# A change to a kernel

A Trainium2 kernel in Tile. Each change is traced through the code before it is run; then its result is given, and at the end why.

## The inputs

From the reference program:

~~~python
D_MODEL = 1024
BATCH = 1
SEQ = 1024
DEPTH = 1
DEC_BATCH = 1
DEC_SEQ = 32
PAST_LEN = 1024
CHUNK = 64
N_HEADS = 8
HEAD_DIM = 64
D_ATTN = N_HEADS * HEAD_DIM
D_CONV = D_MODEL // 2
CONV_WIDTH = 31
D_FF = ((8 * D_MODEL // 3 + 255) // 256) * 256
Q_BLOCK = 128
RMS_EPS = 1e-6
LN_EPS = 1e-5
NEG = -1e30
D_IN = 2 * D_CONV + 3 * D_ATTN + N_HEADS + 2 * D_MODEL
kernel_name = "hybrid_conformer_fox_stream_step"
_drawn_inputs = setup_inputs
def setup_inputs(seed: int = 0) -> dict:
    key = jax.random.key(seed)
    ks = jax.random.split(key, 24)
    L = DEPTH
    def nrm(k, shape, scale):
        return jax.random.normal(k, shape, jnp.float32) * scale
    return {
        "x_prompt": nrm(ks[0], (BATCH, SEQ, D_MODEL), 1.0),
        "x_sample": nrm(ks[1], (DEC_BATCH, DEC_SEQ, D_MODEL), 1.0),
        "cache_k": nrm(ks[2], (L, DEC_BATCH, PAST_LEN, N_HEADS, HEAD_DIM), 1.0),
        "cache_v": nrm(ks[3], (L, DEC_BATCH, PAST_LEN, N_HEADS, HEAD_DIM), 1.0),
        "cache_logf": jax.nn.log_sigmoid(nrm(ks[4], (L, DEC_BATCH, PAST_LEN, N_HEADS), 1.0) + 3.0),
        "state_conv": nrm(ks[5], (L, DEC_BATCH, CONV_WIDTH - 1, D_CONV), 1.0),
        "norm_mix_g": 1.0 + nrm(ks[6], (L, D_MODEL), 0.02),
        "w_in": nrm(ks[7], (L, D_MODEL, D_IN), D_MODEL ** -0.5),
        "b_f": jax.random.uniform(ks[8], (L, N_HEADS), jnp.float32, 1.0, 5.0),
        "w_dw": nrm(ks[9], (L, CONV_WIDTH, D_CONV), CONV_WIDTH ** -0.5),
        "b_dw": nrm(ks[10], (L, D_CONV), 0.02),
        "ln_g": 1.0 + nrm(ks[11], (L, D_CONV), 0.02),
        "ln_b": nrm(ks[12], (L, D_CONV), 0.02),
        "w_conv_pw": nrm(ks[13], (L, D_CONV, D_MODEL), D_CONV ** -0.5),
        "w_attn_o": nrm(ks[14], (L, D_ATTN, D_MODEL), D_ATTN ** -0.5),
        "w_out": nrm(ks[15], (L, D_MODEL, D_MODEL), D_MODEL ** -0.5),
        "norm_ffn_g": 1.0 + nrm(ks[16], (L, D_MODEL), 0.02),
        "w_gate": nrm(ks[17], (L, D_MODEL, D_FF), D_MODEL ** -0.5),
        "w_up": nrm(ks[18], (L, D_MODEL, D_FF), D_MODEL ** -0.5),
        "w_down": nrm(ks[19], (L, D_FF, D_MODEL), D_FF ** -0.5),
        "final_norm_g": 1.0 + nrm(ks[20], (D_MODEL,), 0.02),
    }
def setup_inputs(seed=0):
    import zlib
    import numpy as np
    out = dict(_drawn_inputs(seed))
    spreads = {}
    factors = {'cache_logf': 3.483,
     'b_dw': 4.112,
     'ln_g': 6.708,
     'ln_b': 8.0,
     'norm_ffn_g': 4.089,
     'final_norm_g': 2.942}
    for name, (base, spread) in spreads.items():
        noise = np.random.default_rng([zlib.crc32(name.encode()), seed]).standard_normal(out[name].shape)
        drawn = base * np.exp(spread * noise) if base else spread * noise
        out[name] = __import__('jax').numpy.asarray(drawn.astype(out[name].dtype))
    for name, factor in factors.items():
        out[name] = (out[name] * factor).astype(out[name].dtype)
    return out
~~~

## The kernel

This version passes the check below. Parts that the changes do not touch are left out, as marked.

~~~python
from collections import deque
from contextlib import ExitStack
import concourse.bass as bass
import concourse.tile as tile
from concourse import mybir
from concourse.masks import make_identity
F32 = mybir.dt.float32
FR = mybir.dt.float32r
AF = mybir.ActivationFunctionType
ALU = mybir.AluOpType
PSUM = bass.MemoryType.PSUM
DRAM = bass.MemoryType.DRAM
P = 128
NP = 1024
NS = 32
T = NP + NS
NCH = 3
CH = T // NCH
TT = (128, 128, 96)
KD = 8
H = 8
DC = 512
NFF = 22
W_Q, W_K, W_V, W_F, W_GC, W_GA = 1024, 1536, 2048, 2560, 2568, 3592
HIST = 30
FF_PARTS = (4, 5, 5, 5, 3)
CW = 264
# ... lines 28 to 39 left out
ROW_RATE, OUT_RATE = 0.45, 0.8
LAG = 4
SIG = 13
WARM = 20
A_SUMS = {1: ((0, 0), (1, 1), ALU.add), 2: ((1, 0), (1, 1), ALU.add), 3: ((0, 0),), 4: ((1, 1),),
          5: ((0, 0), (0, 1), ALU.add), 6: ((1, 0), (0, 0), ALU.subtract), 7: ((0, 1), (1, 1), ALU.subtract)}
B_SUMS = {1: ((0, 0), (1, 1), ALU.add), 2: ((0, 0),), 3: ((0, 1), (1, 1), ALU.subtract),
          4: ((1, 0), (0, 0), ALU.subtract), 5: ((1, 1),), 6: ((0, 0), (0, 1), ALU.add), 7: ((1, 0), (1, 1), ALU.add)}
# ... lines 48 to 54 stand in the diff
def f32(ap):
    return ap.bitcast(F32)
class Plan:
    def __init__(self, slack):
        self.pe = self.act = self.dve = 0.0
        self.s_free, self.t_free = 0.0, [0.0, 0.0]
        self.slack = slack
    def on_pe(self, t):
# ... lines 63 to 76 left out
class Thread:
    def __init__(self, gen):
        self.gen, self.at, self.alive = gen, 0.0, True
    def run(self, now):
        if not self.alive or (self.at is not None and self.at > now):
            return False
        try:
            before = self.at
            self.at = next(self.gen)
            return not (before is None and self.at is None)
# ... lines 87 to 89 left out
class Stream:
# ... lines 91 to 93 left out
    def step(self):
# ... lines 95 to 102 left out
    def tick(self):
        self.credit += self.rate
        while self.alive and self.credit >= 1.0:
            self.credit -= 1.0
            self.step()
class Builder:
    def __init__(self, ctx, tc, I, O):
        self.tc, self.nc, self.I, self.O = tc, tc.nc, I, O
        pool = lambda **kw: ctx.enter_context(tc.tile_pool(**kw))
        self.const = pool(name="const", bufs=1)
        self.sp = pool(name="small", bufs=4)
        self.dram = pool(name="scratch", bufs=1, space=DRAM)
        self.rawp = pool(name="raws", bufs=2, side="right")
# ... lines 116 to 124 stand in the diff
        self.po = pool(name="pso", bufs=1, space=PSUM)
        self.n = 0
        self.streams = []
        self.tasks = deque()
        self.clock = 0
        self.plan = Plan(SLACK)
        self.threads = []
    def name(self, s):
        self.n += 1
        return f"{s}{self.n}"
    def U(self, shape, dt=F32, s="u"):
        return self.up.tile([P] + list(shape), dt, tag="u", name=self.name(s))
    def C(self, dt=F32, s="c"):
        return self.cp.tile([P, CH], dt, tag="c", name=self.name(s))
    def raw_tile(self, k):
        return self.rawp.tile([P, KD, P], F32, tag="raw", name=self.name("raw"))[:, 0:k, :]
    def w_tile(self, s, k):
        return self.wtp.tile([P, KD, P], FR, tag="w", name=self.name(s))[:, 0:k, :]
# ... lines 143 to 146 left out
    def K1(self, shape, s):
        return self.const2.tile([P] + shape[1:], F32, tag=s, name=s)
# ... lines 149 to 156 left out
    def tick(self):
        self.clock += 1
        self.plan.on_pe(0.6)
        if self.tasks and self.tasks[0][0] <= self.clock:
            self.tasks.popleft()[1]()
# ... lines 162 to 168 left out
    def drain_threads(self):
        while self.threads:
            self.run_threads()
            known = [t.at for t in self.threads if t.at is not None]
            if self.threads:
                self.plan.pe = max(self.plan.pe + 0.1, min(known, default=0.0))
    def task(self, fn, delay=2):
        self.tasks.append((self.clock + delay, fn))
    def drain_tasks(self):
        while self.tasks:
            self.tasks.popleft()[1]()
    def drain_one(self, s):
        while s.alive:
            s.step()
# ... lines 183 to 185 left out
    def split(self, src, hi, lo, lo_engine=None, hi_engine=None):
        nc = self.nc
        if hi_engine is None:
            nc.scalar.copy(hi, src)
        else:
            hi_engine.tensor_copy(hi, src)
        (lo_engine or nc.gpsimd).tensor_tensor(lo, src, f32(hi), ALU.subtract)
# ... lines 193 to 218 left out
    def constant_loads(self):
        self.col, at = {}, 0
        for nm, n in (("norm_mix_g", 8), ("norm_ffn_g", 8), ("ln_g", 4), ("ln_b", 4), ("b_dw", 4)):
            self.col[nm] = at, n
            at += n
        self.nrows = at
        self.rows = {}
        self.row_load("norm_mix_g", self.nc.scalar)
    def row_load(self, nm, engine):
        n = self.col[nm][1]
        self.rows[nm] = self.C(s="row")[:, 0:P]
        engine.dma_start(self.rows[nm][0:n], self.I[nm].rearrange("o (k p) -> (o k) p", p=P))
    def late_loads(self):
        nc, I = self.nc, self.I
        for nm in list(self.col)[1:]:
            self.row_load(nm, nc.sync)
        self.dwr = self.U([DC], s="dwr")
        nc.sync.dma_start(self.dwr[0:31], I["w_dw"][0])
        self.st = self.U([DC], s="st")
        nc.sync.dma_start(self.st[0:HIST], I["state_conv"][0, 0])
        self.bf = self.S([P, H])
        nc.sync.dma_start(self.bf, I["b_f"].to_broadcast([P, H]))
        self.wfr = self.U([KD, H], s="wfr")
        nc.sync.dma_start(self.wfr, I["w_in"][0].rearrange("(k p) n -> p k n", p=P)[:, :, W_F:W_F + H])
        self.lf = self.U([17, H], s="lf")
        nc.sync.dma_start(self.lf[:, 8:16, :], I["cache_logf"][0, 0].rearrange("(t p) h -> p t h", p=P))
    def constants(self):
        nc, I = self.nc, self.I
# ... lines 247 to 261 left out
        for _ in range(WARM):
            self.transpose(t[:, 0:P], self.ident, P)
    def vectors(self, names):
        nc = self.nc
        t = self.pst()
        for nm in names:
            o, n = self.col[nm]
            self.transpose(t[:, o:o + n], self.rows.pop(nm)[0:n], n)
        o, e = self.col[names[0]][0], sum(self.col[names[-1]])
        nc.vector.tensor_copy(self.vec[:, o:e], t[:, o:e])
    def late_constants(self):
        nc = self.nc
        self.vectors(list(self.col)[1:])
        self.lnb2 = self.K([P, 4], "lnb2")
        at = self.col["ln_b"][0]
        nc.vector.tensor_scalar(self.lnb2, self.vec[:, at:at + 4], 0.5, None, op0=ALU.mult)
# ... lines 278 to 289 left out
        wf = self.wf = self.U([KD, 2 * H], FR, "wf")
        nc.scalar.copy(wf[:, :, 0:H], self.wfr)
# ... lines 292 to 296 left out
    def jobs(self):
        I = self.I
        w_in = I["w_in"][0].rearrange("(k p) n -> p k n", p=P)
        L = []
        win = lambda o: L.append((w_in[:, :, o:o + P], KD))
# ... lines 302 to 305 left out
        gates = [(s, j) for s in range(2) for j in range(8)]
        self.early, self.late = gates[:16 - LATE], gates[16 - LATE:]
        gate = lambda s, j: win((W_GC, W_GA)[s] + P * j)
        for s, j in self.early:
            gate(s, j)
        for p in range(4):
            win(W_V + P * p)
            win(W_Q + P * p)
# ... lines 314 to 323 stand in the diff
    def w_load(self, i, unit=False):
        if i < len(self.L) and i not in self.raw:
            src, k = self.L[i]
            r = self.U([k, P], s="raw") if unit else self.raw_tile(k)
            self.nc.sync.dma_start(r, src)
            self.raw[i] = r
    def w_split(self, i, unit=False, lo_engine=None, hi_engine=None):
        if i >= len(self.L) or i in self.w:
            return
        self.w_load(i)
        k = self.L[i][1]
        if unit:
            hi, lo = self.U([k, P], FR, "whi"), self.U([k, P], FR, "wlo")
        else:
            hi, lo = self.w_tile("whi", k), self.w_tile("wlo", k)
        with self.tc.high_priority(300):
            self.split(self.raw[i], hi, lo, lo_engine or self.w_engine, hi_engine)
        self.plan.on_act(self.plan.pe, 1.0)
        self.w[i] = (hi, lo)
    def products(self, ps, w, rhs, c, ks, n=CH, cols=None):
        nc = self.nc
        hi, lo = w
        m, total = 0, 3 * len(ks)
        for k in ks:
            xh, xl = rhs(k, c)
            for a, b in ((hi, xh), (hi, xl), (lo, xh)):
                lhs = a[:, k, :] if cols is None else a[:, cols, :]
# ... lines 351 to 354 left out
    def dense(self, rhs, evac, unit_next=False):
        i = self.at
        self.at += 1
# ... lines 358 to 361 left out
        for c in range(NCH):
            ps = self.psd()
            self.products(ps, self.w[i], rhs, c, range(self.L[i][1]))
            evac(c, ps[:, :CH])
        del self.w[i], self.raw[i]
    def dense_group(self, n, rhs, evacs, before=lambda c: None):
        i0 = self.at
        self.at += n
        ks = range(self.L[i0][1])
# ... lines 371 to 380 left out
        for i in range(i0, i0 + n):
            del self.w[i], self.raw[i]
    def load_x(self, c, after=lambda r: None):
        nc, I = self.nc, self.I
        tiles = []
        for r, n in enumerate(TT):
            t0 = CH * c + P * r
            x = self.U([NP], s="x")
            e = min(t0 + n, NP)
            nc.sync.dma_start(x[0:e - t0], I["x_prompt"][0, t0:e])
            if e < t0 + n:
                nc.sync.dma_start(x[e - t0:n], I["x_sample"][0])
            tiles.append(x)
            after(r)
        return tiles
    def x_stats(self, c, xs):
# ... lines 397 to 399 left out
        for r, n in enumerate(TT):
            junk = self.U([NP], s="junk")
# ... lines 402 to 411 left out
        for r, n in enumerate(TT):
# ... lines 413 to 415 left out
        for r, n in enumerate(TT):
# ... lines 417 to 426 left out
    def x_transposed(self, c, k, xs, t=None):
        t = t or self.x_bank(k)
        for r, n in enumerate(TT):
            self.transpose(t[:, P * r:P * r + n], xs[r][:n, P * k:P * k + P], n)
        return t[:, :CH]
    def x_feature(self, c, k, xs):
# ... lines 433 to 435 left out
        raw = self.C(s="xT")
        nc.scalar.copy(raw, t)
        nc.sync.dma_start(self.xT[k, :, CH * c:CH * c + CH], raw)
        yield
        yield from self.normed(c, k, raw, nc.vector if k % 2 == 0 else nc.gpsimd)
    def normed(self, c, k, x, lo_engine):
        xf = self.C(s="xf")
        self.nc.vector.scalar_tensor_tensor(xf, x, self.g("norm_mix_g", k), self.rbc[c], op0=ALU.mult, op1=ALU.mult)
        hi, lo = self.C(FR, "xh"), self.C(FR, "xl")
        self.nc.scalar.copy(hi, xf)
# ... lines 446 to 448 left out
    def x_scaled(self, c, k, xs, t):
        nc = self.nc
        if callable(t):
            t = self.x_transposed(c, k, xs, t())
        yield
        hi, lo = self.C(FR, "xh"), self.C(FR, "xl")
        g = self.g("norm_mix_g", k)
        nc.scalar.activation(hi, t, AF.Copy, scale=g)
        raw = self.C(s="xT")
        nc.scalar.copy(raw, t)
        nc.vector.scalar_tensor_tensor(lo, raw, g, f32(hi), op0=ALU.mult, op1=ALU.subtract)
        self.xn[k, c] = (hi, lo)
        nc.sync.dma_start(self.xT[k, :, CH * c:CH * c + CH], raw)
    def first_products(self, xs):
# ... lines 463 to 466 left out
        def products(i, k):
            hi, lo = self.w[i]
            xh, xl = self.xn[k, 0]
            for m, (a, b) in enumerate(((hi, xh), (lo, xh), (hi, xl))):
                nc.tensor.matmul(ps[i][:, :CH], a[:, k, :], b, start=(k + m == 0), stop=(k == 7 and m == 2))
        def step(c, n=1):
            for _ in range(n):
                next(stats[c], None)
        step(0)
        for i in range(2):
            self.w[i] = self.U([KD, P], FR, "whi"), self.U([KD, P], FR, "wlo")
        def split_half(i, s, *engines):
            self.split(*(x[:, 4 * s:4 * s + 4, :] for x in (self.raw[i],) + self.w[i]), *engines)
        split_half(0, 0, nc.vector)
        self.vectors(["norm_mix_g"])
        ts = [self.x_bank(k) for k in range(4)]
        for r, n in enumerate(TT):
            for k in range(4):
                self.transpose(ts[k][:, P * r:P * r + n], xs[0][r][:n, P * k:P * k + P], n)
            if r == 1:
                step(0)
        for k in range(4):
            features[k] = self.x_scaled(0, k, xs[0], ts[k][:, :CH])
            next(features[k])
        for k in range(4, KD):
            features[k] = self.x_scaled(0, k, xs[0], lambda k=k: self.psd() if k == 4 else self.x_bank(k - 5))
        next(features[4])
        for k in range(KD):
# ... lines 495 to 501 left out
            if k + 5 < KD:
# ... lines 503 to 505 left out
        step(0)
        self.w_split(2, True, nc.gpsimd)
        step(0)
        step(1)
        step(0)
        step(1, 2)
# ... lines 512 to 577 left out
    def prep(self, c, xs):
        for _ in self.stats[c]:
            yield
        todo = [self.x_feature(c, k, xs) for k in range(KD)]
        for k in range(KD + 3):
            for i in (k, k - 1, k - 2, k - 3):
                if 0 <= i < KD:
                    next(todo[i], None)
            if c == 1 and k in (0, 1, 3, 6):
                next(self.stats[2])
            yield
# ... lines 589 to 619 left out
        for src, dst in ((lambda t: self.cut[:, t, :], self.O["conv_prompt"]),
                         (lambda t: self.cus[:, t, NS:], self.O["conv_sample"])):
# ... lines 622 to 628 left out
    def sample_conv(self):
        nc = self.nc
        acc = self.accs = self.C(s="accs")[:, 0:P].rearrange("p (t n) -> p t n", n=NS)
        for t in range(4):
            x = self.U([31, NS], s="taps")
            at = self.cus[:, t, :]
# ... lines 635 to 657 left out
        self.accs = None
        self.cu = None
    def norm_conv(self):
        nc, acc, plan = self.nc, self.acc, self.plan
        self.acc = None
        cs = lambda c: slice(CH * c, CH * c + CH)
# ... lines 664 to 673 left out
        for c in range(NCH):
            yield max(plan.ready(e), plan.t_next())
            ps, at = summed(a, c)
# ... lines 677 to 690 left out
        for c in range(NCH):
            yield max(plan.ready(e), plan.t_next())
            ps, at = summed(a, c)
# ... lines 694 to 730 left out
    def forget_products(self):
        nc, I = self.nc, self.I
# ... lines 733 to 745 left out
    def forget(self):
# ... lines 747 to 753 left out
        ws = self.U([9, 16 + 4 * H], s="ws")
# ... lines 755 to 768 left out
        s2 = a
# ... lines 770 to 779 left out
        for _ in range(3):
# ... lines 781 to 809 left out
    def evac_v(self, p, c, ps):
# ... lines 811 to 819 left out
        def part(s):
# ... lines 821 to 823 left out
            ts = slice(4 * s, 4 * s + 4)
            nc.scalar.copy(vt[:, ts, :], t.rearrange("p (a b) -> p a b", b=P))
            for hh in range(2):
                src = vt[:, ts, 64 * hh:64 * hh + 64]
# ... lines 828 to 838 left out
    def evac_k(self, p, c, ps):
# ... lines 840 to 845 left out
        cs = slice(CH * c, CH * c + n)
# ... lines 847 to 877 left out
        hi, lo = self.C(FR, "qh"), self.C(FR, "ql")
        nc.scalar.activation(hi, ps, AF.Copy, scale=-0.125)
# ... lines 880 to 886 left out
    def q_load(self, p, hh, half):
        q = self.U([2, 512], FR, "q")
        src = self.qd[p, :, 64 * hh:64 * hh + 64, 512 * half:512 * half + 512].rearrange("a p n -> p a n")
# ... lines 890 to 892 left out
    def attention(self):
# ... lines 894 to 897 left out
        def prep(n):
            p, hh, g = items[n]
            h = 2 * p + hh
            if g == 0:
                ckb[p, hh] = self.U([NP], s="ckb")
                nc.sync.dma_start(ckb[p, hh], self.cT[0, h:h + 1, 0:NP].to_broadcast([P, NP]))
            if g % 2 == 0:
                qt[p, hh, g // 2] = self.q_load(p, hh, g // 2)
# ... lines 906 to 965 left out
        def finish(n, o):
# ... lines 967 to 973 left out
            if (hh, g) == (1, 3):
                nc.sync.dma_start(self.od[p, :, 0:NP], osb.pop(p))
                self.k.pop(p)
                self.v.pop(p)
# ... lines 978 to 980 left out
        def score_thread():
            for n in range(N):
# ... lines 983 to 985 left out
                for i in (n, n + 1):
                    if i < N and i not in loaded and self.ready.get(items[i][0]):
                        prep(i)
# ... lines 989 to 1002 left out
        def transpose_thread():
            for n in range(N):
# ... lines 1005 to 1018 left out
                lt.pop((n, 0)), lt.pop((n, 1)), crel.pop(n)
                done["t"] += 1
        def value_thread():
            for n in range(N):
# ... lines 1023 to 1025 left out
                for j in range(g + 1):
# ... lines 1027 to 1029 left out
                    values(n, j, pts.pop((n, j)), o)
# ... lines 1031 to 1040 left out
    def sample_attention(self, u):
        nc, I = self.nc, self.I
        cols = slice(256 * u, 256 * u + 256)
        ck = I["cache_k"][0, 0].rearrange("t h d -> t (h d)").rearrange("(a p) c -> p a c", p=P)[:, :, cols]
        cv = I["cache_v"][0, 0].rearrange("t h d -> t (h d)").rearrange("(a p) c -> p a c", p=P)[:, :, cols]
        kr, vr = [], []
        for i in range(2):
            kr.append(self.U([8, P], s="kr"))
# ... lines 1049 to 1056 left out
        for i in range(4):
            r = slice(32 * i, 32 * i + 32)
            nc.gpsimd.affine_select(l[r, NP:T], l[r, NP:T], pattern=[[-1, NS]], compare_op=ALU.is_ge, fill=BIG, base=0,
# ... lines 1060 to 1064 left out
        for i in range(2):
            kT.append(self.U([NP], s="kT"))
            for s in range(2):
# ... lines 1068 to 1071 left out
                nc.scalar.copy(kT[i][:, 512 * s:512 * s + 512], t)
                plan.t_used(plan.on_act(plan.on_pe(0.44), 0.5))
            vr.append(self.U([8, P], s="vr"))
# ... lines 1075 to 1078 left out
        s2 = self.pst()
        for i in range(2):
            r = slice(64 * i, 64 * i + 64)
# ... lines 1082 to 1085 left out
            nc.tensor.matmul(s2[r, 0:NS], q, self.ksf[:, 2 * u + i, :], start=True, stop=True)
        m1, m2, z = self.S([P, 1]), self.S([P, 1]), self.S([P, 1])
        nc.vector.tensor_tensor_reduce(l[:, 0:NP], s, l[:, 0:NP], 1.0, 3e38, ALU.add, ALU.min, m1)
        nc.vector.tensor_tensor_reduce(l[:, NP:T], s2[:, 0:NS], l[:, NP:T], 1.0, m1, ALU.add, ALU.min, m2)
# ... lines 1090 to 1096 left out
        for a in range(2):
# ... lines 1098 to 1101 left out
            nc.scalar.copy(pT[:, 4 * a:4 * a + 4, :], t.rearrange("p (a b) -> p a b", b=P))
# ... lines 1103 to 1106 left out
        self.transpose(t[0:NS, 0:P], l[:, NP:T], P)
        nc.scalar.copy(pT2[0:NS], t[0:NS, 0:P])
        plan.t_used(plan.on_act(plan.on_pe(0.1), 0.3))
        yield max(plan.ready(max(plan.t_free)), vr_at)
        for i in range(2):
# ... lines 1112 to 1114 left out
            r = slice(64 * i, 64 * i + 64)
# ... lines 1116 to 1118 left out
            for hh in range(2):
                b = slice(64 * hh, 64 * hh + 64)
# ... lines 1121 to 1127 left out
    def gates(self, blocks):
        nc = self.nc
        for s, j in blocks:
            def evac(c, ps):
                x = self.C(s="gate")
                if (s, j) in self.late:
                    nc.scalar.copy(x, ps)
                else:
                    nc.scalar.activation(x, ps, AF.Sigmoid)
                nc.sync.dma_start(self.gd[s, j, :, CH * c:CH * c + CH], x)
                if (s, j) == self.late[-3] and c < 2:
                    g = self.U([T], s="g")
                    nc.sync.dma_start(g, self.gd[0, c])
                    self.loaded[c] = [g[:, CH * i:CH * i + CH] for i in range(NCH)]
                if (s, j) == self.late[-1]:
                    self.conv_operand(c)
            self.dense(self.rx, evac)
    def gate_load(self, s, j, c):
        x = self.C(s="gate")
        self.nc.sync.dma_start(x, self.gd[s, j, :, CH * c:CH * c + CH])
        return x
    def conv_operand(self, c):
        nc = self.nc
        for k in range(KD):
            del self.xn[k, c]
        for t in range(4):
            self.cc[t, c] = self.C(FR, "cch"), self.C(FR, "ccl")
            for i, x in enumerate(self.cc[t, c]):
                nc.sync.dma_start(f32(x), self.ccd[t, i, :, CH * c:CH * c + CH])
    def mixers(self, region):
        nc = self.nc
        rc = lambda k, c: self.cc[k, c]
        loaded = self.loaded
        def gated(j):
            for i in (j, j + 1):
                if i < 8 and i not in loaded:
                    loaded[i] = [self.gate_load(0, i, c) for c in range(NCH)]
# ... lines 1165 to 1171 stand in the diff
            self.dense(rc, gated(j))
        self.cc.clear()
        self.drain_threads()
        region.close()
    def pools(self):
        self.phase.close()
        self.phase = ExitStack()
        return lambda **kw: self.phase.enter_context(self.tc.tile_pool(reuse_waits="tile", **kw))
    def tokens_in_pairs(self):
        pool = self.pools()
        self.pa, self.pb = pool(name="first", bufs=N_A), pool(name="second", bufs=N_B)
        self.tp = pool(name="passing", bufs=N_D)
        self.wx = pool(name="weights2", bufs=N_WX)
        self.rawx = pool(name="raws2", bufs=2)
        self.sums = pool(name="sums", bufs=2)
        self.pd = pool(name="psd2", bufs=7, space=PSUM)
        self.pt = pool(name="pst2", bufs=1, space=PSUM)
        I = self.I
# ... lines 1190 to 1198 stand in the diff
    def Q(self, pool, dt=F32, s="q"):
        return pool.tile([P, 4, CW], dt, tag="q", name=self.name(s))
    def D(self, s="d"):
        return self.tp.tile([P, 2, CW], F32, tag="d", name=self.name(s))
    def start_queue(self, queue, slots):
        self.queue, self.slots, self.raws, self.taken, self.begun = queue, slots, {}, 0, 0
    def fetch(self, ahead):
        while self.begun < min(self.taken + ahead, len(self.queue)):
            i, src = self.begun, self.queue[self.begun]
            k = src.shape[1]
            r = self.raw_in_turn(i % self.slots if i >= 4 else 0, k)
            self.nc.sync.dma_start(r, src)
            self.raws[i] = r
            self.begun += 1
    def raw_in_turn(self, i, k):
        if i < 2:
            return self.raw_tile(k)
        return self.rawx.tile([P, KD, P], F32, tag="raw", name=self.name("rawx"))[:, 0:k, :]
    def take(self):
        self.fetch(1)
        r = self.raws.pop(self.taken)
        self.taken += 1
        return r
    def block(self, later=False):
        r = self.take()
        k = r.shape[1]
        if k <= 4:
            t = self.w_tile("whl", KD)
            hi, lo = t[:, 0:k, :], t[:, 4:4 + k, :]
        else:
            hi, lo = self.w_tile("whi", k), self.w_tile("wlo", k)
        self.nc.scalar.copy(hi, r)
        low = lambda engine: engine.tensor_tensor(lo, r, f32(hi), ALU.subtract)
        if later:
            return (hi, lo), low
        low(self.nc.gpsimd)
        return hi, lo
    def block_products(self, ps, w, rhs, n):
        hi, lo = w
        m, total = 0, 3 * hi.shape[1]
        for k in range(hi.shape[1]):
            xh, xl = rhs(k)
            for a, b in ((hi, xh), (hi, xl), (lo, xh)):
                self.nc.tensor.matmul(ps[:, :n], a[:, k, :], b, start=(m == 0), stop=(m == total - 1))
                m += 1
    def attn_out(self):
# ... lines 1245 to 1258 stand in the diff
            x = o.pop(0)
            if c == 3:
# ... lines 1261 to 1268 stand in the diff
            self.block_products(ps, w, lambda k: (oh[c][0][:, k, :], oh[c][1][:, k, :]), CW)
            nc.vector.tensor_mul(g[:, c, :], ps[:, :CW], g[:, c, :])
        def sums(j, g, m, p):
            if j % 2 == 0:
                mx[p, j // 2] = self.Q(self.pb, FR, "mh"), self.Q(self.pb, FR, "ml")
            cs = slice(2 * p, 2 * p + 2)
            x = g[:, cs, :]
            nc.vector.tensor_add(x, x, m[:, cs, :])
            b = 2 * (j % 2)
            hi, lo = (t[:, b:b + 2, :] for t in mx[p, j // 2])
            nc.scalar.copy(hi, x)
            lows.append(lambda: nc.vector.tensor_tensor(lo, x, f32(hi), ALU.subtract))
        def low():
            while lows:
# ... lines 1283 to 1294 stand in the diff
                products(j, ws[j], gm[j][0], c)
                if c % 2:
                    sums(j, *gm[j], c // 2)
            low()
            if c < 2:
                split_o(c + 2)
            if c == 2:
                nxt = loads(3)
                self.fetch(3)
                w = self.block()
        ws, gm = None, None
        for j in range(3, 8):
            (g, m), wj = nxt, w
# ... lines 1308 to 1316 stand in the diff
                    sums(j, g, m, c // 2)
            g = m = None
        low()
        self.mx = mx
        return w
    def out_proj(self, w):
        nc = self.nc
        xts, accs = [], []
        work = None
        self.z = [{}, {}]
        def xt_load(p, j):
            xts.append(self.D("xt"))
            o = 2 * CW * p
            nc.sync.dma_start(xts[-1].rearrange("p c n -> p (c n)"), self.xT[j, :, o:o + 2 * CW])
        def sum_squares():
            if len(accs) == 2:
                x = accs.pop()
                nc.vector.tensor_add(accs[0], accs[0], x)
# ... lines 1335 to 1345 stand in the diff
            if n + 1 < len(order):
                xt_load(*order[n + 1])
            wj, xt = w, xts.pop(0)
            w, low = self.block(True) if n + 1 < len(order) else (None, None)
            sq = self.D("sq")
            for c in range(2):
                if j % 4 == 0:
                    h[j // 4, c] = self.Q((self.pa, self.pb)[p], s="h")
                ps = self.psd()
                self.block_products(ps, wj, lambda k: (x[:, 2 * (k % 2) + c, :] for x in self.mx[p, k // 2]), CW)
                x = h[j // 4, c][:, j % 4, :]
                nc.vector.tensor_add(x, ps[:, :CW], xt[:, c, :])
                o = CW * (2 * p + c)
                nc.sync.dma_start(self.hd[j, :, o:o + CW], x)
                nc.scalar.activation(sq[:, c, :], x, AF.Square)
                if c == 0:
# ... lines 1362 to 1372 stand in the diff
            if j == 7:
                for k in range(4):
# ... lines 1375 to 1384 stand in the diff
        for c, t in enumerate((self.pst(), self.psd())):
            nc.tensor.matmul(t[:, :CW], self.ones, acc[:, c, :], start=True, stop=True)
            nc.scalar.activation(r[:, c, :], t[:, :CW], AF.Ln, bias=self.eps_rms, scale=1.0 / 1024)
            nc.scalar.activation(a[:, c, :], t[:, :CW], AF.Identity, bias=self.eps_rms, scale=1.0 / 1024)
        acc = None
        nc.scalar.activation(r, r, AF.Exp, scale=-0.5)
        nc.vector.scalar_tensor_tensor(a, a, -0.5, r, op0=ALU.mult, op1=ALU.mult)
# ... lines 1392 to 1395 left out
        left = {q: sum(q in B_SUMS[i] for i in order) for q in h}
        normed = set()
        low = None
        pool = (self.pa, self.pb)[p]
        for i in order:
# ... lines 1401 to 1409 left out
            if len(normed) == 4:
                r = None
            x = h[terms[0]]
            if len(terms) > 1:
                x = self.Q(self.pb, s="sum")
                nc.vector.tensor_tensor(x, h[terms[0]], h[terms[1]], terms[2])
            for q in terms[:2]:
# ... lines 1417 to 1427 stand in the diff
        self.low_part(p, pool, *low)
    def low_part(self, p, pool, i, x, hi):
# ... lines 1430 to 1435 stand in the diff
        def prep(steps):
            for step in steps.split():
                at = int(step[1])
                i = ORDER[at]
                terms = A_SUMS[i]
                a = [r[b][:, 4 * h:4 * h + 4, :] for b, h in terms[:2]]
                if step[0] == "s":
                    if len(terms) > 1:
# ... lines 1444 to 1454 stand in the diff
    def seven_products(self, w, p, between):
        nc = self.nc
        banks = {}
        t, s, y = self.D("t"), self.D("t"), self.D("y")
        t1, t2, t5 = t[:, 0, :], t[:, 1, :], s[:, 0, :]
        y0, y1 = y[:, 0, :], y[:, 1, :]
        copies = {1: t1, 5: t5, 2: t2}
        add = lambda out, a, b, op=ALU.add: nc.vector.tensor_tensor(out, a, b, op)
        for i in ORDER:
            b = BANK[i]
            first = b not in banks
            if first:
                banks[b] = self.psd()[:, :CW]
            hi, lo = w[i]
            zh, zl = self.z[p][i]
            for k in range(4):
                for m, (x, z) in enumerate(((hi, zh), (hi, zl), (lo, zh))):
                    nc.tensor.matmul(banks[b], x[:, k, :], z[:, k, :], start=first and k == m == 0,
                                     stop=i not in copies and k == 3 and m == 2, skip_group_check=True)
            between()
            if i in copies:
                nc.scalar.copy(copies[i], banks[b])
# ... lines 1477 to 1490 left out
                nc.vector.tensor_mul(y0, banks["c"], y0)
        return y
    def unit_load(self, f):
        out = []
        for i, src in enumerate(self.units[f]):
            r = self.raw_in_turn(2 * self.turn + i, KD)
            self.nc.sync.dma_start(r, src)
# ... lines 1498 to 1515 stand in the diff
                    nonlocal w, step
                    if prep and step in steps:
                        w = prep(steps[step])
                    step += 1
                    if n < 2 and p == 0 and n + step > 2:
                        for _ in range(1 + (n + step > 3)):
                            next(work, None)
                if n == p == 1:
                    for _ in work:
                        pass
                y = self.seven_products(cur, p, between)
                o = 2 * CW * p
                queue = nc.scalar if n == NFF else nc.sync
                queue.dma_start(self.hidd[f, :, o:o + 2 * CW], y.rearrange("p c n -> p (c n)"))
                y = None
            if n + 3 < len(order):
                raws.append(self.unit_load(order[n + 3]))
            cur = prep = None
        self.z = w = None
    def ffn_down(self, region):
        nc = self.nc
        pool = self.pools()
        first = pool(name="hidden", bufs=3 * FF_PARTS[0])
        self.up = pool(name="units2", bufs=34 - 3 * FF_PARTS[0])
        self.pd = pool(name="psd3", bufs=4, space=PSUM)
        self.pS = pool(name="pss3", bufs=1, space=PSUM)
        self.pt = pool(name="pst3", bufs=2, space=PSUM)
        wd = self.I["w_down"][0].rearrange("(k p) n -> p k n", p=P)
# ... lines 1544 to 1551 left out
        self.fetch(2)
        w = self.block()
        def hidden(f0, part):
            nf = FF_PARTS[part]
            pool = self.up if part % 2 else first
            new = lambda pool, dt, s: pool.tile([P, T], dt, tag="u", name=self.name(s))
            out = [(new(pool, FR, "hh"), new(pool, FR, "hl")) for _ in range(nf)]
            xs = [new(self.up if part else first, F32, "hid") for _ in range(nf)]
            chunks = [slice(CH * c, CH * c + CH) for c in range(NCH)]
            for cs in chunks if f0 == 1 else (slice(0, T),):
                for f, x in enumerate(xs):
                    nc.sync.dma_start(x[:, cs], self.hidd[(f0 + f) % NFF, :, cs])
            for cs in chunks:
                for x, (hi, lo) in zip(xs, out):
                    self.split(x[:, cs], hi[:, cs], lo[:, cs], nc.vector)
            return out
        hid = hidden(f0, 0)
        for part, nf in enumerate(FF_PARTS):
# ... lines 1570 to 1575 left out
            for j in range(KD):
                if part == 0:
                    h = self.U([T], s="h")
                    nc.sync.dma_start(h, self.hd[j])
                    self.h.append(h)
                h, wj = self.h[j], w
                self.fetch(2)
                if j < KD - 1 or part + 2 < len(FF_PARTS):
                    w = self.block()
# ... lines 1585 to 1592 left out
    def last_part(self, nf, rh):
        nc, I = self.nc, self.I
        ws = []
        for f in range(nf):
            r = self.take()
            hi, lo = self.U([KD, P], FR, "whi"), self.U([KD, P], FR, "wlo")
            self.split(r, hi, lo)
            ws.append((hi, lo))
        self.gf = self.U([NP], s="gf")
        nc.sync.dma_start(self.gf, I["final_norm_g"].rearrange("(o n) -> o n", o=1).to_broadcast([P, NP]))
        self.npair = 0
        ht = []
        for c in range(NCH - 1):
            for j in range(KD):
                ps = self.psd()
                m = 0
                for f in range(nf):
                    xh, xl = rh(f, c)
                    hi, lo = ws[f]
# ... lines 1612 to 1618 left out
            if c == 0:
                self.streams.append(Stream(self.residual_rows(ht), ROW_RATE))
            self.streams.append(Stream(self.output(c), OUT_RATE))
# ... lines 1622 to 1624 left out
        for r, n in enumerate(TT):
# ... lines 1626 to 1629 left out
            for s, (a, e) in enumerate(parts):
                ps = self.psd()
                cols = slice(a, e)
                m = 0
                for f in range(nf):
                    xh, xl = (x[:, P * r:P * r + n] for x in rh(f, c))
                    hi, lo = (x.rearrange("p k n -> p (k n)")[:, cols] for x in ws[f])
# ... lines 1637 to 1641 left out
                nc.vector.tensor_add(h[:n, cols], ps[:n, :e - a], h[:n, cols])
                nc.scalar.activation(y[:n, cols], h[:n, cols], AF.Square, accum_out=ss[:n, s:s + 1])
                nc.gpsimd.tensor_tensor(h[:n, cols], h[:n, cols], self.gf[:n, cols], ALU.mult)
# ... lines 1645 to 1647 left out
    def row_tile(self):
        return self.U([NP], s="y")
    def row_psum(self):
        self.npair += 1
        if self.npair % 2:
            ps = self.pss()
            return ps[:, 0:512], ps[:, 512:NP]
        return self.pst(), self.pst()
    def transpose_rows(self, c, r, n, ps):
        o = CH * c + P * r
        for k in range(KD):
# ... lines 1659 to 1661 left out
    def residual_rows(self, ht):
        for r, n in enumerate(TT):
# ... lines 1664 to 1666 left out
            for s in range(2):
                self.nc.scalar.copy(h[:n, 512 * s:512 * s + 512], ps[s][:n])
            ht.append(h)
            yield
    def output(self, c):
        nc = self.nc
        yield
        for r, n in enumerate(TT):
# ... lines 1675 to 1682 left out
    def write_rows(self, c, r, x, ss, y):
# ... lines 1684 to 1696 left out
        if c < NCH - 1:
            nc.vector.tensor_mul(rstd[:n], rstd[:n], q[:n])
            for s in range(2):
                cols = slice(512 * s, 512 * s + 512)
                nc.vector.scalar_tensor_tensor(y[:n, cols], x[s][:n], rstd[:n], self.gf[:n, cols], op0=ALU.mult,
                                               op1=ALU.mult)
        elif r + 1 < len(TT):
# ... lines 1704 to 1707 left out
        e = min(t0 + n, NP)
# ... lines 1709 to 1711 left out
    def build(self):
# ... lines 1713 to 1718 left out
        self.w_engine = nc.gpsimd
        D = lambda shape, s: self.dram.tile(shape, F32, name=s)
        self.xT = D([KD, P, T], "xT")
        self.qd = D([4, 2, P, NP], "qd")
        self.cT = D([2, H, T], "cT")
        self.od = D([4, P, NP], "od")
        self.ccd = D([4, 2, P, T], "ccd")
# ... lines 1726 to 1731 stand in the diff
        self.ksout = tok("k_sample")
        self.jobs()
        self.constant_loads()
        with self.tc.manual_schedule(engines={mybir.EngineType.SP}):
            r0 = self.raw[0] = self.raw_tile(KD)
            half = lambda s: nc.sync.dma_start(r0[:, 4 * s:4 * s + 4, :], self.L[0][0][:, 4 * s:4 * s + 4, :])
            xs = {0: self.load_x(0, lambda r: r == 0 and half(0))}
# ... lines 1739 to 1753 left out
        for i in range(4):
            del self.w[i], self.raw[i]
        self.at = 4
# ... lines 1757 to 1759 left out
        self.streams.append(cv)
# ... lines 1761 to 1766 left out
        self.gates(self.early)
        self.forget_products()
        self.streams.append(Stream(self.forget(), FORGET_RATE))
# ... lines 1770 to 1783 left out
        self.gates(self.late)
# ... lines 1785 to 1794 left out
_INS = ["x_prompt", "x_sample", "cache_k", "cache_v", "cache_logf", "state_conv", "norm_mix_g", "w_in", "b_f", "w_dw",
        "b_dw", "ln_g", "ln_b", "w_conv_pw", "w_attn_o", "w_out", "norm_ffn_g", "w_gate", "w_up", "w_down",
# ... lines 1797 to 1801 left out
def kernel(**inputs):
# ... lines 1803 to 1806 left out
    arrays, I, O = {}, {}, {}
    for name in _INS:
        a = _np.ascontiguousarray(inputs[name])
        arrays[f"in_{name}"] = a
        I[name] = nc.dram_tensor(f"in_{name}", a.shape, F32, kind="ExternalInput").ap()
    for name, shape in _OUTS:
        O[name] = nc.dram_tensor(f"out_{name}", shape, F32, kind="ExternalOutput").ap()
    with tile.TileContext(nc) as tc, ExitStack() as ctx:
        Builder(ctx, tc, I, O).build()
    r = _run(nc, [arrays], core_ids=[0])
    return tuple(r.results[0][f"out_{name}"] for name, _ in _OUTS)
~~~

## The check

Each version is built for the chip and then run in the instruction-level simulator with its race detector on. The run must end, and the outputs must be finite and agree with the reference within bounds. A version can fail by a data race, a semaphore race, a deadlock, NaN or inf, wrong values, a read of memory that it has not written, or a refusal by the build. The simulator fills memory that was never written with NaN and refuses most reads of bytes that still belong to an earlier tile. Tile gives a tile its slot at its first write; tiles of one tag take their slots in the order in which the code first writes them, while other ready work may be reordered; a deadlock over slots is found when the kernel is built. The race detector takes semaphore waits and drains, with what follows from them, as order. Queue order serves between TensorE's matmuls and transposes, except in the row-tile case below; on another engine it does not order a compute instruction's write after an earlier compute instruction's read, whatever the distance. It also counts as data races, when nothing orders them, two engines on one PSUM bank and 32-partition quadrant, reads included; two matmuls from different row tiles of one tiling mode into one bank and quadrant; and two Pool instructions in which different Q7 cores both read or both write the same 16 partitions, the cores being counted from each operand's start partition. A wait on an engine's compute instruction covers its earlier compute instructions. Most reads of SBUF or PSUM bytes last written under another tensor's name are refused, padding included.

## Change 1, to the kernel above

~~~diff
--- before.py
+++ after.py
@@ -48,7 +48,6 @@
 ORDER = (1, 5, 2, 6, 7, 3, 4)
 EARLY = (1, 5, 7, 4, 3, 2, 6)
 STEPS = {0: "s0", 1: "p0", 2: "s3", 3: "p3", 4: "s4", 5: "p4", 8: "s1", 9: "s2 p1", 10: "p2", 11: "p5", 13: "p6"}
-STEPS_0 = {0: "s0", 1: "s1 p0", 2: "s2 p1", 3: "s3 p2", 4: "s4 p3", 5: "p4 p5", 6: "p6"}
 STEPS_1 = {7: "s0", 8: "s3 p0", 9: "s4 p3", 10: "s1 p4", 11: "s2 p1", 12: "p2 p5", 13: "p6"}
 FIRST = {1: "s0", 2: "s1 p0", 3: "s2 p1", 4: "s3 p2", 5: "s4 p3", 6: "p4", 7: "p5 p6"}
 BANK = {1: "a", 5: "b", 2: "c", 6: "d", 7: "a", 3: "b", 4: "c"}
@@ -116,9 +115,9 @@
         self.wtp = pool(name="weights", bufs=4, side="right")
         self.phase = ExitStack()
         pool = lambda **kw: self.phase.enter_context(tc.tile_pool(**kw))
-        self.const2 = pool(name="const2", bufs=1)
         self.up = pool(name="units", bufs=N_U)
         self.cp = pool(name="chunks", bufs=N_C)
+        self.const2 = pool(name="const2", bufs=1)
         self.pd = pool(name="psd", bufs=3, space=PSUM)
         self.pS = pool(name="pss", bufs=1, space=PSUM)
         self.pt = pool(name="pst", bufs=2, space=PSUM)
@@ -314,10 +313,12 @@
             win(W_K + P * p)
         for s, j in self.late:
             gate(s, j)
-        for w in (I["w_conv_pw"][0], I["w_attn_o"][0]):
-            w = w.rearrange("(k p) n -> p k n", p=P)
-            for j in range(8):
-                L.append((w[:, :, P * j:P * j + P], 4))
+        w = I["w_conv_pw"][0].rearrange("(k p) n -> p k n", p=P)
+        for j in range(8):
+            L.append((w[:, :, P * j:P * j + P], 4))
+        w = self.wo = I["w_attn_o"][0].rearrange("(k p) n -> p k n", p=P)
+        for j in range(2):
+            L.append((w[:, :, P * j:P * j + P], 4))
         self.L = L
         self.raw, self.w = {}, {}
         self.at = 0
@@ -1165,7 +1166,7 @@
             x = loaded.pop(j)
             def evac(c, ps):
                 nc.vector.tensor_mul(x[c], ps, x[c])
-                (nc.sync if j < 7 else nc.gpsimd).dma_start(self.md[j, :, CH * c:CH * c + CH], x[c])
+                (nc.sync if j < 5 else nc.gpsimd).dma_start(self.md[j, :, CH * c:CH * c + CH], x[c])
             return evac
         self.dense_group(2, rc, (gated(0), gated(1)))
         for j in range(2, 8):
@@ -1190,9 +1191,9 @@
         rows = lambda w: w.rearrange("(k p) n -> p k n", p=P)
         cols = lambda w, j: w[:, :, P * j:P * j + P]
         n = len(self.L)
-        self.start_queue([x for x, _ in self.L[-8:]] + [cols(rows(I["w_out"][0]), j) for _ in range(2) for j in range(8)], 4)
+        self.start_queue([cols(self.wo, j) for j in range(8)] + [cols(rows(I["w_out"][0]), j) for _ in range(2) for j in range(8)], 4)
         for i in range(2):
-            self.raws[i] = self.raw.pop(n - 8 + i)
+            self.raws[i] = self.raw.pop(n - 2 + i)
         self.begun = 2
         wg, wu = rows(I["w_gate"][0]), rows(I["w_up"][0])
         self.units = [(cols(wg, f), cols(wu, f)) for f in range(NFF)]
@@ -1245,14 +1246,31 @@
         nc = self.nc
         late = set(self.late)
         o = []
-        for c in range(4):
+        def load_o(c):
             o.append(self.Q(self.pa, s="o"))
             e = min(CW, NP - CW * c)
             nc.sync.dma_start(o[c][:, :, 0:e], self.od[:, :, CW * c:CW * c + e].rearrange("a p n -> p a n"))
+        def gates(j):
+            return [self.Q(self.pb if j < 3 else self.pa, s="gate") for _ in range(2)]
+        def load(x, src, p=None):
+            cs = slice(0, 4) if p is None else slice(2 * p, 2 * p + 2)
+            ts = slice(CW * cs.start, CW * cs.stop)
+            nc.sync.dma_start(x[:, cs, :].rearrange("p c n -> p (c n)"), src[:, ts])
+        gm = [gates(j) for j in range(3)]
+        load_o(0)
+        load_o(1)
+        for p in range(2):
+            for j in range(3):
+                load(gm[j][0], self.gd[1, j], p)
+            if p == 0:
+                load_o(2)
+                load_o(3)
+            for j in range(3):
+                load(gm[j][1], self.md[j], p)
         def loads(j):
-            out = [self.Q(pool, s="gate") for pool in (self.pa, self.pb if j < 3 else self.pa)]
+            out = gates(j)
             for x, src in zip(out, (self.gd[1, j], self.md[j])):
-                nc.sync.dma_start(x.rearrange("p c n -> p (c n)"), src)
+                load(x, src)
             return out
         oh, mx, lows = {}, {}, []
         def split_o(c):
@@ -1261,8 +1279,9 @@
                 nc.vector.tensor_copy(x[:, :, NP - CW * c:CW], self.os)
             oh[c] = self.Q(self.pa, FR, "oh"), self.Q(self.pa, FR, "ol")
             self.split(x, *oh[c], nc.vector)
-        def gate(j, g):
+        def gate(j, g, p=None):
             if (1, j) in late:
+                g = g if p is None else g[:, 2 * p:2 * p + 2, :]
                 nc.scalar.activation(g, g, AF.Sigmoid)
         def products(j, w, g, c):
             ps = self.psd()
@@ -1283,12 +1302,12 @@
                 lows.pop(0)()
         split_o(0)
         ws = [self.block() for _ in range(2)]
-        gm = [loads(j) for j in range(3)]
+        self.fetch(2)
         split_o(1)
-        self.fetch(2)
-        for j in range(3):
-            gate(j, gm[j][0])
         for c in range(4):
+            if c % 2 == 0:
+                for j in range(3):
+                    gate(j, gm[j][0], c // 2)
             for j in range(3):
                 if j == 2 and c == 0:
                     ws.append(self.block())
@@ -1308,9 +1327,11 @@
             gate(j, g)
             self.fetch(3)
             nxt = loads(j + 1) if j < 7 else None
-            w = self.block()
+            w, wlow = self.block(True) if j == 7 else (self.block(), None)
             for c in range(4):
                 products(j, wj, g, c)
+                if c == 0 and wlow:
+                    wlow(nc.vector)
                 if c % 2 == 0:
                     low()
                 else:
@@ -1335,11 +1356,21 @@
         order = [(p, j) for p in range(2) for j in range(8)]
         xt_load(0, 0)
         nc.scalar.preload_act_table_set("natural_log_exp_and_others")
-        first = [self.Q(self.pa, s="raw").rearrange("p c n -> p (c n)")[:, 0:NP].rearrange("p (k n) -> p k n", n=P)
-                 for _ in range(2)]
-        for r, src in zip(first, self.units[0]):
-            nc.sync.dma_start(r, src)
-        prep = self.unit_weights(first, nc.vector, [self.wx] * 7)
+        def tile(dt, s):
+            return self.Q(self.pa, dt, s).rearrange("p c n -> p (c n)")[:, 0:NP].rearrange("p (k n) -> p k n", n=P)
+        preps = []
+        for f in range(2):
+            r = [tile(F32, "raw") for _ in range(2)]
+            for x, src in zip(r, self.units[f]):
+                nc.sync.dma_start(x, src)
+            preps.append(self.unit_weights(r, nc.vector, tile if f else [self.wx] * 7))
+            r = x = None
+        def store(steps):
+            out = preps[1](steps)
+            for i in list(out):
+                hi, lo = out.pop(i)
+                for a, x in enumerate((hi, lo)):
+                    nc.sync.dma_start(self.w1d[ORDER.index(i), :, 4 * a:4 * a + 4, :], f32(x))
         h = {}
         for n, (p, j) in enumerate(order):
             self.fetch(3)
@@ -1362,11 +1393,13 @@
                     if low:
                         low(nc.vector)
                     sum_squares()
+                    if n in FIRST:
+                        preps[0](FIRST[n])
                     if n == 8:
                         work = self.pair_operand(0, h0, accs.pop(), EARLY)
                         h0 = None
                 elif n in FIRST:
-                    prep(FIRST[n])
+                    store(FIRST[n])
                 for _ in range((c if n == 8 else 1 + c) if work else 0):
                     next(work, None)
             accs.append(sq)
@@ -1375,10 +1408,13 @@
                     del self.mx[p, k]
                 if p == 0:
                     h0, h = h, {}
+            if n == 14:
+                self.turn = 0
+                self.third = self.unit_load(2)
         sum_squares()
         for _ in work:
             pass
-        self.unit, self.work = prep(""), self.pair_operand(1, h, accs.pop(), ORDER)
+        self.unit, self.work = preps[0](""), self.pair_operand(1, h, accs.pop(), ORDER)
     def pair_operand(self, p, h, acc, order):
         nc = self.nc
         a, r = self.D("na"), self.D("nr")
@@ -1417,11 +1453,11 @@
                 left[q] -= 1
                 if left[q] == 0:
                     del h[q]
-            hi = self.Q(pool, FR, "zh")
-            nc.scalar.copy(hi, x)
             yield
             if low:
                 self.low_part(p, pool, *low)
+            hi = self.Q(pool, FR, "zh")
+            nc.scalar.copy(hi, x)
             low = i, x, hi
             x = None
             yield
@@ -1430,6 +1466,8 @@
         lo = self.Q(pool, FR, "zl")
         self.nc.vector.tensor_tensor(lo, x, f32(hi), ALU.subtract)
         self.z[p][i] = hi, lo
+    def wx_tile(self, pool):
+        return pool.tile([P, KD, P], FR, tag="w", name=self.name("whl"))
     def unit_weights(self, r, lo_engine, pools):
         nc = self.nc
         out, sums = {}, {}
@@ -1444,11 +1482,11 @@
                         sums[i] = self.sums.tile([P, 4, P], F32, tag="s", name=self.name("ws"))
                         nc.vector.tensor_tensor(sums[i], a[0], a[1], terms[2])
                 else:
-                    t = pools[at].tile([P, KD, P], FR, tag="w", name=self.name("whl"))
+                    t = pools(FR, "whl") if callable(pools) else self.wx_tile(pools[at])
                     out[i] = t[:, 0:4, :], t[:, 4:8, :]
                     self.split(sums.pop(i, a[0]), *out[i], lo_engine)
                 a = None
-                if len(out) == 7:
+                if step == "p6":
                     r.clear()
             return out
         return prep
@@ -1498,18 +1536,26 @@
             out.append(r)
         self.turn = 1 - self.turn
         return out
+    def second_unit(self):
+        out = {}
+        for at, i in enumerate(ORDER):
+            t = self.wx_tile(self.wtp if at < 3 else self.wx)
+            self.nc.sync.dma_start(f32(t), self.w1d[at])
+            out[i] = t[:, 0:4, :], t[:, 4:8, :]
+        return out
     def ffn_up(self):
         nc = self.nc
         order = list(range(NFF)) + [0]
-        self.turn = 0
-        raws = deque([self.unit_load(order[1]), self.unit_load(order[2])])
+        raws = deque([self.third])
         w, work = self.unit, self.work
-        self.unit = self.work = None
+        self.third = self.unit = self.work = None
         for n, f in enumerate(order):
             cur, prep = w, None
-            if raws:
-                prep = self.unit_weights(raws.popleft(), nc.gpsimd if n else nc.vector, [self.wtp] * 3 + [self.wx] * 4)
-            steps = (STEPS_0, STEPS_1, STEPS)[min(n, 2)]
+            if n == 0:
+                w = self.second_unit()
+            elif raws:
+                prep = self.unit_weights(raws.popleft(), nc.gpsimd, [self.wtp] * 3 + [self.wx] * 4)
+            steps = STEPS_1 if n == 1 else STEPS
             step = 0
             for p in (0, 1) if 0 < n < NFF else (n > 0,):
                 def between():
@@ -1726,6 +1772,7 @@
         self.gd = D([2, KD, P, T], "gd")
         self.md, self.hd = D([KD, P, T], "md"), D([KD, P, T], "hd")
         self.hidd = D([NFF, P, T], "hidd")
+        self.w1d = D([7, P, KD, P], "w1d")
         tok = lambda nm: self.O[nm][0, 0].rearrange("t h d -> t (h d)")
         self.kout = tok("k_prompt").rearrange("(t p) c -> p t c", p=P)
         self.vout = tok("v_prompt").rearrange("(t p) c -> p t c", p=P)
~~~

### Trace

1. Hunks in order.
 - `STEPS_0` removed.
 - `self.const2` is opened after `units` and `chunks` instead of before them; same pool, same `bufs`.
 - `jobs`: `w_attn_o` contributes 2 blocks to `L` instead of 8; `self.wo` is kept.
 - `mixers`: the `md` stores of j = 5, 6 move from the SP queue to the Pool queue.
 - `tokens_in_pairs`: the queue is built from `self.wo`; preloaded raws are taken at `n - 2 + i`.
 - `attn_out`: loads of `o`, gates and `md` are issued up front, split by pair p; `gate` takes p; the block of j = 7 splits its low part late on Vector.
 - `out_proj`: two units are prepared; unit 1 goes through `store` to DRAM `w1d`; unit 2's raws are loaded at n == 14.
 - `pair_operand`: the `zh` tile is made after the previous `low_part`.
 - `wx_tile`, callable `pools`, and `r.clear()` on `p6`.
 - `second_unit` loads `w1d` into `wtp`/`wx` tiles; `ffn_up` calls it at n == 0.
 - `build`: `w1d` [7, P, KD, P] is added.

2. `STEPS_0`: its only printed use was `(STEPS_0, STEPS_1, STEPS)[min(n, 2)]`, which is replaced. At n = 0, `prep` is None, so `if prep and step in steps` never indexes `STEPS`. Closed.

3. `L`: the last two entries are now `w_attn_o` blocks 0 and 1. `n - 2 + i` gives indices n-2 and n-1. Were these loaded into `self.raw`? Before, n-8 and n-7 were popped, so the loader ran at least two blocks beyond the last conv block. The conv blocks end at n-3 now and at n-9 before, so the same lookahead reaches n-2 and n-1. `w_load` guards `i < len(self.L)`. Could lookahead previously have loaded or split further ahead, at n-6? That would be a third raw for rawp (2 slots), which has to wait until one of them is released; the bound is now safer. A lookahead split of n-2 would also have occurred before at n-8. The lookahead lines are left out, but the relative distance is unchanged. Closed.

4. Queue: 8 + 16 = 24 entries, as before. Slots: `raw_in_turn(i % 4 if i >= 4 else 0, k)`; i = 2, 3 use rawp, i = 4, 5 rawp, 6, 7 rawx, and so on. Tile i = 2 in rawp waits for raw 0 to be released, which the first `block()` does. `src.shape[1]` is 4 for `wo` columns. Closed.

5. `md` stores on Pool: j = 5, 6, 7 use SWDGE; fp32 to fp32, so no cast. Readers load `md[5]` in `loads(5)` from SP. Tile tracks DRAM tiles and emits the semaphore waits. SP no longer waits for the late vector multiplies before issuing attn_out loads. Closed.

6. `attn_out` allocation order by first write. Pools pa and pb have tag "q". Writes to pb: p = 0 `gm[0][0]`, `gm[1][0]`, `gm[2][0]`, then `gm[0][1]`, `gm[1][1]`, `gm[2][1]`: six pb tiles. Before, g went to pa and m to pb, three each. Pa now gets o0, o1, o2, o3, then oh/ol of c = 0 and 1, which is 8, against 4 + 3 + 4 = 11 before. Pb adds the `mx` tiles: `mh`, `ml` at p = 0, j = 0 and j = 2, then p = 1: 8 tiles over j < 3. So pb needs 6 + 8 = 14 within the first loop; before it was 3 + 8 = 11.
 `gm` is dropped by `ws, gm = None, None` after the loop, but Tile's release follows the last access, not Python's reference. N_B is left out. Later, `mx` reaches 2 * 4 * 2 = 16 pb tiles, all alive through `attn_out`, since `self.mx = mx` carries p 0, 1 and k 0..3 with two each. So N_B is at least 16, unless tiles are released earlier, which they cannot be because `out_proj` reads them. 14 fits in 16. With j = 3 the sums go into j = 2's tiles; the j = 4 pairs need 4 more: 12 `mx` by then, with 6 gates released. Closed.

7. Pa in the later loop: `loads(3)` at c == 2 writes two pa tiles; live are o-derived oh/ol for 4 chunks (8) plus o's unreleased. At c = 0 `split_o(2)`, at c = 1 `split_o(3)`, so the o tiles are popped by then. At c = 2: 8 + 2 = 10, and `loads(4)` makes 12. Before, c = 2 had 8 + 3 + 2 = 13 with the three g still alive. Demand falls. Closed.

8. Partial loads: `x[:, cs, :]` of [P, 4, CW] at p = 0 covers chunks 0, 1; `ts` is 0:528. At p = 1, 528:1056 = T. Together they fill the tile. `gate(j, g, p)` is called at c = 0 and c = 2, covering slices before `products` of c = 0, 1 and c = 2, 3. `sums` at c = 1 uses chunks 0, 1 of m, and at c = 3 chunks 2, 3. Closed. The `load_o(2)` and `load_o(3)` order against `split_o(0)`: `o.pop(0)` is applied only after all four are appended, and `o[c]` inside `load_o` indexes the full list. Closed. For c = 3, e = min(264, 1024 - 792 = 232), and the rest is filled from `self.os`, as printed.

9. j = 7 block: `block(True)` returns `((hi, lo), low)`. This is w_out block 0, k = 8, used first in `out_proj`. `wlow(nc.vector)` runs at c = 0 of the same trip, so `lo` is written before `return w`. `low` in `block` reads `r`, held by the closure; its raw slot is next needed by a later fetch. At j = 7, `self.fetch(3)` precedes `block`. Raw tiles reuse slots in order; the release depends on the Vector read, which is already issued without waiting on those later loads. For j < 7, `wlow` is None. Closed.

10. `out_proj` pa demand. Per unit, raws are 2 tiles. For f = 0 they are 2 pa, f = 1 another 2 pa. At that point oh/ol and gates are dead. `h` at p = 0 takes pa: j // 4 in 0, 1 by c in 0, 1 = 4 tiles. `store` makes temporary pa tiles, one per index (hi and lo share it), freed when the stores finish. `pair_operand(0, ...)` takes zh/zl from pa: 7 * 2 = 14 tiles, from n = 8 on. Before: raws 2 + h 4, then z 14.
 Timing: FIRST keys 1..7, so both units finish at n = 7, before n = 8 starts the z tiles. The peak before n = 8 is 4 raws + 4 h + few temporaries = about 10. In the z phase, 4 h plus 14 z with h retired as `left` reaches 0, unchanged except that zl of i-1 is now written before zh of i. That keeps the count no larger at each moment. Closed for pa.

11. FIRST: {1: s0, 2: "s1 p0", ..., 7: "p5 p6"}. At c == 0, `preps[0](FIRST[n])`; at c == 1 the `elif` runs `store`. Before, c == 0 did not run prep, so each unit gets one call per n. Sums pool has 2 buffers: at n = 2, unit 0's s1 follows s0 (A_SUMS[1] and A_SUMS[5] are sums), p0 consumes the first. Now two units share it. First writes: U0 s0, U1 s0 (n = 1), then n = 2 c = 0: U0 "s1 p0": s1 is written first and needs a slot, while U0 s0 is still live until p0.

12. That deserves the order by hand. Slots after n = 1: A = U0 sum(ORDER[0] = 1), B = U1 sum(1). At n = 2, c = 0, steps are "s1", then "p0". s1: i = 5, A_SUMS[5] has three terms, so `len(terms) > 1` holds and `self.sums.tile(...)` with tag "s" is written. It is the third tile of a two-slot tag, so it needs slot A, whose last reader is U0's p0 split, later in program order. Can p0 be scheduled first? The rule given is only that tiles of one tag are first written in code order, while other ready work may be reordered. U0's p0 reads sum(1) and writes `wx` tile; `hi` copy on ScalarE, `lo` on Vector. The s1 write is not ready for lack of a slot; p0's instructions are ready and do not depend on s1. They can go first, release A, and s1 then proceeds. The subtract on Vector is also behind s1 in code, but a waiting allocation does not hold other ready work. The scheduler orders by a priority heap and either takes a slot or emits a wait. Closed as no cycle, if reordering is permitted as stated.

13. Continue: n = 2, c = 1: U1 s1 needs B, freed by U1 p0, likewise reorderable, and p0 writes a pa tile with free slots. n = 3 "s2 p1": i = 2, a sum; n = 4 "s3 p2": i = 6; n = 5 "s4 p3": i = 7; each same pattern. p5 (3) and p6 (4) use `a[0]` directly with no sums. No tile's reader waits on a later sum. Does Python release matter? `sums.pop(i, a[0])` drops it at p0. Closed.

14. `r.clear()` at p6: `a` is set to None before; p6 is last in FIRST, and in STEPS/STEPS_1. `STEPS` order: p5 at 11, p6 at 13, and p1..p4 by 10. Needed because `out` is emptied by `store`. `out.pop(i)` for every entry; `preps[0]("")` returns seven entries of unit 0. Closed. `r = x = None` in the loop drops the raws; the list is held by `unit_weights`.

15. `store`: `self.w1d[at, :, 4a:4a+4, :]` from `f32(x)`, x [P, 4, P]. FR to F32 views: no cast, SP queue legal. Indices `ORDER.index(i)` 0..6, both halves. `second_unit` reads `w1d[at]` whole into [P, KD, P]: all written. `f32(t)` of FR tile as a DMA target: `conv_operand` does `dma_start(f32(x), ...)` on FR tiles. Values were rounded by the split. Closed.

16. `self.wx` demand: unit 0 uses 7 `wx`. `second_unit` takes 3 wtp and 4 wx at n = 0, as unit 1's prep did before. Its loads wait for slots freed by `seven_products` on unit 0, if N_WX is below 11. Wtp: 4 slots with w_out blocks each hi+lo; free after `out_proj`. The seven DMAs are on SP in order: at < 3 to wtp, then wx. A waiting SP queue also holds `hidd` stores and `unit_load(3)` behind; those feed later work only, and wx slots free as n = 0's products run. n = 0 depends on `self.z[0]`, built by `work` of p = 0, which is not on SP. Products of n = 0 need only w, z[0] and banks. No cycle.

17. Raws: at n == 14, `turn = 0`, `unit_load(2)` takes rawp slots 0, 1 (2*0 + i < 2). Queue items i = 20, 21 use rawp, 22, 23 rawx; `fetch(3)` at n = 14 has begun up to 24. The new rawp tiles wait for blocks 20, 21 to be split, and those were taken at n ≤ 13. Items 22, 23 are in rawx. No cycle. Then turn = 1: `order[3]` at n = 0 goes to rawx. Next `order[4]` to rawp after unit 2 is split at n = 1. At n = 0, `raws` has one entry, left for n = 1: unit 2; n = 1 appended order[4]; matches w for n = 2. The sequence holds.

18. `work` at n = 0, 1: `if n < 2 and p == 0 and n + step > 2` still steps the p = 1 operand; `n == p == 1` drains it. `preload` unaffected. `pair_operand` count of yields is unchanged; `hi` is written after `yield`, and `x` still lives. `del h[q]` precedes the copy: with one term x itself holds the tile. `low = i, x, hi` keeps it. Closed.

19. Pool position: `const2` moved above `chunks`; `region`, in `mixers`, closes a scope opened in unseen lines. Same total size; only addresses change, within one `phase` stack closed together, in reverse order. The new `tokens_in_pairs` pools reuse those addresses under tile-level waits. Closed.

20. Ranking: no certain fault was met. The riskiest access is `second_unit` reading `w1d`, closed by the tracked DRAM tile and the full coverage in `for a, x in enumerate((hi, lo))`; the sums slots in step 12 come second. The forecast is that the version passes.

Verdict before the run: it passes the check (chance of passing: 73 in 100).

### Result

The version deadlocked.

~~~text
DeadlockException: Deadlock detected!
Tile ws1426_8302 (needed by I-8303, InstTensorTensor from kernel.py::1483) is waiting for a slot of tag 's' of pool 'sums' (bufs=2); all of that tag's slots are held by ws1417_8232, ws1419_8262.
If the tiles on a line above must be live at the same time, raise bufs= for their tag or give some of them another tag.
  line 1861, in kernel: with tile.TileContext(nc) as tc, ExitStack() as ctx:
~~~

## Trying a fix

Step 12 found this cycle and closed it wrongly: `ws1417_8232` and `ws1419_8262` are its slots A and B, `ws1426_8302` is unit 0's `s1`. The run shows that `p0` is not brought forward. Each `p` must precede the next `s` in `FIRST`; no third buffer is then needed.

~~~diff
--- before.py
+++ after.py
@@ -50,5 +50,5 @@
 STEPS = {0: "s0", 1: "p0", 2: "s3", 3: "p3", 4: "s4", 5: "p4", 8: "s1", 9: "s2 p1", 10: "p2", 11: "p5", 13: "p6"}
 STEPS_1 = {7: "s0", 8: "s3 p0", 9: "s4 p3", 10: "s1 p4", 11: "s2 p1", 12: "p2 p5", 13: "p6"}
-FIRST = {1: "s0", 2: "s1 p0", 3: "s2 p1", 4: "s3 p2", 5: "s4 p3", 6: "p4", 7: "p5 p6"}
+FIRST = {1: "s0", 2: "p0 s1", 3: "p1 s2", 4: "p2 s3", 5: "p3 s4", 6: "p4", 7: "p5 p6"}
 BANK = {1: "a", 5: "b", 2: "c", 6: "d", 7: "a", 3: "b", 4: "c"}
 def f32(ap):
~~~

Each unit now reads its sum before it writes the next one, so two units hold at most two `sums` slots, and every release precedes the write that needs it. The values and the space are unchanged, and `STEPS` and `STEPS_1` serve one unit at a time. The remaining risk is a hidden slot fault: `second_unit` asks for four `wx` tiles before the products of unit 0 free any, which rests on the tensor queue going on while SP waits. Chance of passing: 80 in 100.

The patched version passed the check.

The run confirms that the new order in `FIRST` lets the build finish and the check pass; the patched version was not run on a chip. The patch cures the fault and keeps both preparations. It gives up writing a unit's next sum before the split of its previous one. The `wx` worry rests on the left-out `N_WX`; no deadlock arose there. The printed `STEPS` and `STEPS_1` need no mending.

## Why change 1 failed

A first write needs a free slot of its tag: one not yet taken, or one whose tile is released by work that can be scheduled while the write waits. Reads that stand before the write in code are the ones to count on. The message shows that neither kind of slot was there: every slot of the tag was held by a tile not yet released. Why the scheduler did not move the split ahead is not shown; likely the blocked Vector add holds back the later Vector subtract of the split.

In the kernel before the change only one unit was prepared here, so "s1" took the second slot and "p0" freed the first before "s2".

On a chip. The build stops while the instructions are being ordered, so no program exists and nothing reaches a chip.

The trace in hindsight. Step 12 went wrong. It found the place and the order exactly, then closed it with "Closed as no cycle, if reordering is permitted as stated". It assumed without checking that work standing after a write that waits for a slot would be pulled ahead of it. That other ready work may be reordered does not promise this, least of all for the split's `lo`, which goes to `nc.vector`, the engine of the waiting add. The printed schedule was enough to show the danger: "s0" twice, then "s1" before any "p0", gives three in code order against `bufs=2`.

Step 13 repeated the error with "each same pattern" and "No tile's reader waits on a later sum"; the question was whether a sum's write waits on a later reader. Step 20 then ranked the sums slots behind the `w1d` read and called no fault certain. The patched version passed with both units and two slots, so a change of the order alone was enough.

To carry over. When a second user joins a pool with few slots, count the live tiles of the tag in code order at each first write. If the write that needs one more slot stands before the read that would free it, and both are on one engine whose order `manual_schedule` fixes, do not rely on the scheduler to swap them.
